# Second-norm tail and first-expert dispatch: split router logits, ScalarE scaling of the sample tile, permuted one-hot row gather

A Trainium2 kernel in raw Bass, reviewed for correctness before it was run.

## The reference

~~~python
import jax, jax.numpy as jnp
from jax import lax
import numpy as np
D_MODEL = 1024
BATCH = 1
SEQ = 256
DEPTH = 1
DEC_BATCH = 8
DEC_SEQ = 8
PAST_LEN = 2048
PAGE_SIZE = 128
W_LRU = D_MODEL
N_LRU_BLOCKS = 8
LRU_BLOCK = W_LRU // N_LRU_BLOCKS
CONV_WIDTH = 4
LRU_C = 8.0
RWKV_HEAD = 64
N_RWKV_HEADS = D_MODEL // RWKV_HEAD
W_RWKV = N_RWKV_HEADS * RWKV_HEAD
LORA_W = 64
LORA_A = 64
LORA_G = 160
RWKV_COLS = 3 * W_RWKV + LORA_W + LORA_A + LORA_G
GN_EPS = 64e-5
IN_COLS = 2 * W_LRU + RWKV_COLS + 2 * D_MODEL
N_GROUPS = 4
EXPERTS_PER_GROUP = 8
N_EXPERTS = N_GROUPS * EXPERTS_PER_GROUP
D_EXPERT = 256
TOP_K_INNER = 2
NORM_EPS = 1e-6
kernel_name = 'hawk_rwkv7_hier_moe_step'
def _rmsnorm(x, gain):
    xf = x.astype(jnp.float32)
    return xf * lax.rsqrt(jnp.mean(xf * xf, axis=-1, keepdims=True) + NORM_EPS) * gain
def _causal_conv(xa, buf, w, b):
    T = xa.shape[1]
    xp = jnp.concatenate([buf.astype(jnp.float32), xa.astype(jnp.float32)], axis=1)
    out = b + sum(w[j] * xp[:, j:j + T] for j in range(CONV_WIDTH))
    return out, xp[:, T:]
def _lin_combine(left, right):
    a_l, b_l = left
    a_r, b_r = right
    return a_l * a_r, a_r * b_l + b_r
def _rglru(x, h0, wx, bx, wa, ba, a_param, reset_first):
    B, T, _ = x.shape
    x = x.astype(jnp.float32)
    xb = x.reshape(B, T, N_LRU_BLOCKS, LRU_BLOCK)
    gate_x = jax.nn.sigmoid(jnp.einsum('btnd,nde->btne', xb, wx).reshape(B, T, W_LRU) + bx)
    gate_a = jax.nn.sigmoid(jnp.einsum('btnd,nde->btne', xb, wa).reshape(B, T, W_LRU) + ba)
    log_a = LRU_C * gate_a * jax.nn.log_sigmoid(a_param)
    a = jnp.exp(log_a)
    mult = jnp.sqrt(-jnp.expm1(2.0 * log_a))
    if reset_first:
        mult = mult.at[:, 0].set(1.0)
    bterm = x * gate_x * mult
    a_cum, b_cum = lax.associative_scan(_lin_combine, (a, bterm), axis=1)
    h = b_cum + a_cum * h0.astype(jnp.float32)[:, None]
    return h, h[:, -1]
def _wkv_scan(r, decay, k, v, aa, bb, S0):
    def step(S, inp):
        r_t, w_t, k_t, v_t, a_t, b_t = inp
        Sa = jnp.einsum('bhij,bhj->bhi', S, a_t)
        S = S * w_t[:, :, None, :] + Sa[..., None] * b_t[:, :, None, :] + v_t[..., None] * k_t[:, :, None, :]
        y = jnp.einsum('bhij,bhj->bhi', S, r_t)
        return S, y
    xs = tuple(jnp.moveaxis(z, 1, 0) for z in (r, decay, k, v, aa, bb))
    S, ys = lax.scan(step, S0, xs)
    return jnp.moveaxis(ys, 0, 1), S
def _rwkv7(P, prev, S0, mu, w0, w2, a0, a2, g2, k_k, k_a, r_k, ln_w, ln_b):
    B, T, _ = P.shape
    P = P.astype(jnp.float32)
    P_prev = jnp.concatenate([prev.astype(jnp.float32)[:, None], P[:, :-1]], axis=1)
    Pm = P + (P_prev - P) * mu
    c1, c2, c3 = W_RWKV, 2 * W_RWKV, 3 * W_RWKV
    r, k, v, xw, xa, xg = jnp.split(Pm, [c1, c2, c3, c3 + LORA_W, c3 + LORA_W + LORA_A], axis=-1)
    w_log = -jax.nn.softplus(-(w0 + jnp.tanh(xw) @ w2)) - 0.5
    decay = jnp.exp(-jnp.exp(w_log))
    a = jax.nn.sigmoid(a0 + xa @ a2)
    g = jax.nn.sigmoid(xg) @ g2
    hs = (B, T, N_RWKV_HEADS, RWKV_HEAD)
    kk = (k * k_k).reshape(hs)
    kk = kk / jnp.maximum(jnp.sqrt(jnp.sum(kk * kk, axis=-1, keepdims=True)), 1e-12)
    k = k * (1.0 + (a - 1.0) * k_a)
    rh, kh, vh, ah = r.reshape(hs), k.reshape(hs), v.reshape(hs), a.reshape(hs)
    y, S = _wkv_scan(rh, decay.reshape(hs), kh, vh, -kk, kk * ah, S0.astype(jnp.float32))
    mean = jnp.mean(y, axis=-1, keepdims=True)
    var = jnp.mean(jnp.square(y - mean), axis=-1, keepdims=True)
    yn = ((y - mean) * lax.rsqrt(var + GN_EPS)).reshape(B, T, W_RWKV) * ln_w + ln_b
    bonus = jnp.sum(rh * kh * r_k, axis=-1, keepdims=True) * vh
    out = (yn + bonus.reshape(B, T, W_RWKV)) * g
    return out, P[:, -1], S
def _hier_moe(x, rg, rgb, re, reb, wg, wu, wd):
    B, T, D = x.shape
    t = x.reshape(B * T, D)
    pg = jax.nn.softmax((t @ rg + rgb).astype(jnp.float32), axis=-1)
    p_top, g_idx = lax.top_k(pg, 1)
    le = (t @ re + reb).astype(jnp.float32).reshape(-1, N_GROUPS, EXPERTS_PER_GROUP)
    le_g = jnp.take_along_axis(le, g_idx[:, :, None], axis=1)[:, 0]
    q, e_idx = lax.top_k(jax.nn.softmax(le_g, axis=-1), TOP_K_INNER)
    q = q / jnp.sum(q, axis=-1, keepdims=True)
    w_grp = jnp.sum(jax.nn.one_hot(e_idx, EXPERTS_PER_GROUP) * q[..., None], axis=1)
    comb = (jax.nn.one_hot(g_idx[:, 0], N_GROUPS)[:, :, None] * w_grp[:, None, :] * p_top[:, :, None]).reshape(-1, N_EXPERTS)
    h = jax.nn.silu(jnp.einsum('nd,edf->nef', t, wg)) * jnp.einsum('nd,edf->nef', t, wu)
    h = h * comb[:, :, None]
    y = jnp.einsum('nef,efd->nd', h, wd)
    return y.reshape(B, T, D)
def _layer(x, conv_buf, h0, shift_prev, wkv0, reset_first, norm1, w_in, conv_w, conv_b, lru_wx, lru_bx, lru_wa, lru_ba, lru_a_param, rwkv_mu, rwkv_w0, rwkv_w2, rwkv_a0, rwkv_a2, rwkv_g2, rwkv_k_k, rwkv_k_a, rwkv_r_k, rwkv_ln_w, rwkv_ln_b, w_out, norm2, router_group, router_group_b, router_expert, router_expert_b, exp_gate, exp_up, exp_down):
    xn = _rmsnorm(x, norm1)
    proj = xn @ w_in
    s1 = W_LRU
    s2 = 2 * W_LRU
    s3 = s2 + RWKV_COLS
    s4 = s3 + D_MODEL
    lru_x, lru_y, rw, gate_lru, gate_rwkv = jnp.split(proj, [s1, s2, s3, s4], axis=-1)
    xc, new_conv = _causal_conv(lru_x, conv_buf, conv_w, conv_b)
    h, h_last = _rglru(xc, h0, lru_wx, lru_bx, lru_wa, lru_ba, lru_a_param, reset_first)
    out_lru = h * jax.nn.gelu(lru_y)
    out_rwkv, new_shift, new_wkv = _rwkv7(rw, shift_prev, wkv0, rwkv_mu, rwkv_w0, rwkv_w2, rwkv_a0, rwkv_a2, rwkv_g2, rwkv_k_k, rwkv_k_a, rwkv_r_k, rwkv_ln_w, rwkv_ln_b)
    merged = jax.nn.sigmoid(gate_lru) * out_lru + jax.nn.sigmoid(gate_rwkv) * out_rwkv
    x = x + merged @ w_out
    x = x + _hier_moe(_rmsnorm(x, norm2), router_group, router_group_b, router_expert, router_expert_b, exp_gate, exp_up, exp_down)
    return x, new_conv, h_last, new_shift, new_wkv
def setup_inputs(seed: int = 0) -> dict:
    key = jax.random.key(seed)
    ks = iter(jax.random.split(key, 64))
    f32 = jnp.float32
    def nrm(shape, scale):
        return scale * jax.random.normal(next(ks), shape, f32)
    def uni(shape, lo, hi):
        return jax.random.uniform(next(ks), shape, f32, lo, hi)
    L = DEPTH
    a_lru = uni((L, W_LRU), 0.9, 0.999) ** (1.0 / LRU_C)
    return {
        'x_prompt': nrm((BATCH, SEQ, D_MODEL), 1.0),
        'x_sample': nrm((DEC_BATCH, DEC_SEQ, D_MODEL), 1.0),
        'state_conv': nrm((L, DEC_BATCH, CONV_WIDTH - 1, W_LRU), 1.0),
        'state_lru': nrm((L, DEC_BATCH, W_LRU), 0.5),
        'state_shift': nrm((L, DEC_BATCH, RWKV_COLS), 1.0),
        'state_wkv': nrm((L, DEC_BATCH, N_RWKV_HEADS, RWKV_HEAD, RWKV_HEAD), 0.3),
        'norm1': 1.0 + nrm((L, D_MODEL), 0.05),
        'w_in': nrm((L, D_MODEL, IN_COLS), D_MODEL ** -0.5),
        'conv_w': nrm((L, CONV_WIDTH, W_LRU), CONV_WIDTH ** -0.5),
        'conv_b': nrm((L, W_LRU), 0.02),
        'lru_wx': nrm((L, N_LRU_BLOCKS, LRU_BLOCK, LRU_BLOCK), LRU_BLOCK ** -0.5),
        'lru_bx': nrm((L, W_LRU), 0.02),
        'lru_wa': nrm((L, N_LRU_BLOCKS, LRU_BLOCK, LRU_BLOCK), LRU_BLOCK ** -0.5),
        'lru_ba': nrm((L, W_LRU), 0.02),
        'lru_a_param': jnp.log(a_lru) - jnp.log1p(-a_lru),
        'rwkv_mu': uni((L, RWKV_COLS), 0.0, 1.0),
        'rwkv_w0': uni((L, W_RWKV), -6.0, 1.0),
        'rwkv_w2': nrm((L, LORA_W, W_RWKV), 0.5 * LORA_W ** -0.5),
        'rwkv_a0': nrm((L, W_RWKV), 0.1),
        'rwkv_a2': nrm((L, LORA_A, W_RWKV), 0.5 * LORA_A ** -0.5),
        'rwkv_g2': nrm((L, LORA_G, W_RWKV), LORA_G ** -0.5),
        'rwkv_k_k': 0.85 + nrm((L, W_RWKV), 0.05),
        'rwkv_k_a': 1.0 + nrm((L, W_RWKV), 0.05),
        'rwkv_r_k': nrm((L, N_RWKV_HEADS, RWKV_HEAD), 0.1),
        'rwkv_ln_w': 1.0 + nrm((L, W_RWKV), 0.05),
        'rwkv_ln_b': nrm((L, W_RWKV), 0.02),
        'w_out': nrm((L, D_MODEL, D_MODEL), D_MODEL ** -0.5),
        'norm2': 1.0 + nrm((L, D_MODEL), 0.05),
        'router_group': nrm((L, D_MODEL, N_GROUPS), D_MODEL ** -0.5),
        'router_group_b': nrm((L, N_GROUPS), 0.01),
        'router_expert': nrm((L, D_MODEL, N_EXPERTS), D_MODEL ** -0.5),
        'router_expert_b': nrm((L, N_EXPERTS), 0.01),
        'exp_gate': nrm((L, N_EXPERTS, D_MODEL, D_EXPERT), D_MODEL ** -0.5),
        'exp_up': nrm((L, N_EXPERTS, D_MODEL, D_EXPERT), D_MODEL ** -0.5),
        'exp_down': nrm((L, N_EXPERTS, D_EXPERT, D_MODEL), D_EXPERT ** -0.5),
        'final_norm': 1.0 + nrm((D_MODEL,), 0.05),
    }
def reference(x_prompt, x_sample, state_conv, state_lru, state_shift, state_wkv, norm1, w_in, conv_w, conv_b, lru_wx, lru_bx, lru_wa, lru_ba, lru_a_param, rwkv_mu, rwkv_w0, rwkv_w2, rwkv_a0, rwkv_a2, rwkv_g2, rwkv_k_k, rwkv_k_a, rwkv_r_k, rwkv_ln_w, rwkv_ln_b, w_out, norm2, router_group, router_group_b, router_expert, router_expert_b, exp_gate, exp_up, exp_down, final_norm):
    f32 = jnp.float32
    hp = x_prompt
    hs = x_sample
    conv_p, lru_p, shift_p, wkv_p = [], [], [], []
    conv_s, lru_s, shift_s, wkv_s = [], [], [], []
    for l in range(DEPTH):
        lp = (norm1[l], w_in[l], conv_w[l], conv_b[l], lru_wx[l], lru_bx[l], lru_wa[l], lru_ba[l], lru_a_param[l], rwkv_mu[l], rwkv_w0[l], rwkv_w2[l], rwkv_a0[l], rwkv_a2[l], rwkv_g2[l], rwkv_k_k[l], rwkv_k_a[l], rwkv_r_k[l], rwkv_ln_w[l], rwkv_ln_b[l], w_out[l], norm2[l], router_group[l], router_group_b[l], router_expert[l], router_expert_b[l], exp_gate[l], exp_up[l], exp_down[l])
        hp, c, h, s, w = _layer(hp, jnp.zeros((BATCH, CONV_WIDTH - 1, W_LRU), f32), jnp.zeros((BATCH, W_LRU), f32), jnp.zeros((BATCH, RWKV_COLS), f32), jnp.zeros((BATCH, N_RWKV_HEADS, RWKV_HEAD, RWKV_HEAD), f32), True, *lp)
        conv_p.append(c)
        lru_p.append(h)
        shift_p.append(s)
        wkv_p.append(w)
        hs, c, h, s, w = _layer(hs, state_conv[l], state_lru[l], state_shift[l], state_wkv[l], False, *lp)
        conv_s.append(c)
        lru_s.append(h)
        shift_s.append(s)
        wkv_s.append(w)
    y_prompt = _rmsnorm(hp, final_norm)
    y_sample = _rmsnorm(hs, final_norm)
    return (y_prompt, y_sample, jnp.stack(conv_p), jnp.stack(lru_p), jnp.stack(shift_p), jnp.stack(wkv_p), jnp.stack(conv_s), jnp.stack(lru_s), jnp.stack(shift_s), jnp.stack(wkv_s))
_drawn_inputs = setup_inputs
def setup_inputs(seed=0):
    import zlib
    import numpy as np
    out = dict(_drawn_inputs(seed))
    spreads = {}
    factors = {'lru_bx': 8.0,
     'lru_ba': 8.0,
     'router_group_b': 4.088,
     'router_expert_b': 3.698,
     'rwkv_ln_b': 5.541}
    for name, (base, spread) in spreads.items():
        noise = np.random.default_rng([zlib.crc32(name.encode()), seed]).standard_normal(out[name].shape)
        drawn = base * np.exp(spread * noise) if base else spread * noise
        out[name] = __import__('jax').numpy.asarray(drawn.astype(out[name].dtype))
    for name, factor in factors.items():
        out[name] = (out[name] * factor).astype(out[name].dtype)
    return out
~~~

## The kernel before

This version passed the check below.

Parts that the change does not touch are left out, as marked.

~~~python
from contextlib import ExitStack
import concourse.bass as bass
from concourse import mybir
F32 = mybir.dt.float32
I32 = mybir.dt.int32
U32 = mybir.dt.uint32
ALU = mybir.AluOpType
ACT = mybir.ActivationFunctionType
AX = mybir.AxisListType
P = 128
D = 1024
KC = D // P
NPROMPT = 256
NB, TB = 8, 8
NSAMPLE = NB * TB
N = NPROMPT + NSAMPLE
TILES = [(0, 128), (128, 128), (256, 64)]
HEAD = 64
PAIRS = 8
CH = 64
NCH = NPROMPT // CH
BLK = 32
RWKV = 3 * D + 64 + 64 + 160
NMU = 27
GN_EPS = 64e-5
EPS = 1e-6
E_M05 = 0.6065306597126334
NG, NE_G, NE, DE = 4, 8, 32, 256
CAP = 64
NOV = (2 * N) // (CAP + 1)
QROWS = 512
RING = 6
EMPTY = 4096
COL = {"lx": 0, "ly": D, "r": 2 * D, "k": 3 * D, "v": 4 * D, "gl": 2 * D + RWKV, "gr": 3 * D + RWKV}
NEXT = ("zw", "r", "za", "k", "v", "ss", "lx")
TURN = [("ly", "a"), ("zw", "a"), ("za", "a"), ("bon", "a"), ("r", "a"), ("k", "a"), ("v", "a"), ("gl", "a"),
# ... lines 37 to 48 left out
AHEAD = Products([(n, dict(TURN)[n]) for n in ("r", "zw", "za", "k", "v", "ss", "lx")], [])
FULL = Products(TURN, AHEAD.order)
ROWS = [(4 * g, 4 * g + 4) for g in range(6)] + [(24, 26), (26, 27)]
OWN = [x for x in TURN if x[0] not in NEXT]
LAST = Products(OWN[:2] + [(f"rows{g}", "a") for g in range(6)] + OWN[2:3] + [("rows6", "a"), ("rows7", "a")] + OWN[3:], AHEAD.order)
VEC = {"conv_w": 0, "conv_b": 32, "lru_bx": 40, "lru_ba": 48, "a_param": 56, "w0": 64, "a0": 72,
       "k_k": 80, "k_a": 88, "r_k": 96, "ln_w": 104, "ln_b": 112, "norm1": 120}
VECTORS = [("norm1", "norm1"), ("w0", "rwkv_w0"), ("a0", "rwkv_a0"), ("lru_bx", "lru_bx"), ("lru_ba", "lru_ba"),
           ("a_param", "lru_a_param"), ("k_k", "rwkv_k_k"), ("conv_w", "conv_w"), ("conv_b", "conv_b"),
           ("k_a", "rwkv_k_a"), ("r_k", "rwkv_r_k"), ("ln_w", "rwkv_ln_w"), ("ln_b", "rwkv_ln_b")]
CONST = {}
# ... lines 60 to 65 left out
NCONST = _at
NFIRST = CONST["blk"][0]
def make_consts():
# ... lines 69 to 90 left out
    put("m0", np.tile(1.0 - start, (P, 1)))
    put("m1", np.tile(start * 1.0, (P, 1)))
# ... lines 93 to 96 left out
    put("e64", np.tile(np.arange(NE) * CAP + 1, (P, 1)))
    put("g4", np.tile(NG - np.arange(NG), (P, 1)))
    put("g8", np.tile(NE_G - np.arange(NE_G), (P, 1)))
    put("j9", np.tile(np.arange(NOV), (P, 1)))
    put("misc", np.tile([[-0.5 * E_M05, GN_EPS, EPS, 1.0]], (P, 1)))
    put("j64", np.tile(np.arange(CAP) + 1, (P, 1)))
    put("k64", np.tile(np.arange(NE + NOV + 1) * CAP + 0.5, (P, 1)))
# ... lines 104 to 118 left out
DVE_AHEAD = 29
DVE_LRU, DVE_TAIL = 4, 5
DVE_PER = 57
def hawk_rwkv7_moe(nc, a, o):
    ctx = ExitStack()
    with ctx:
        def sb(name, shape, dt=F32):
            return ctx.enter_context(nc.sbuf_tensor(name, shape, dt))
        sems = {}
        def S(name):
            if name not in sems:
                sems[name] = ctx.enter_context(nc.semaphore("s_" + name))
            return sems[name]
        bank = [ctx.enter_context(nc.psum_tensor(f"bank{j}", [P, 512], F32)) for j in range(8)]
# ... lines 133 to 140 left out
        NROWS = NMU + 2 * KC
# ... lines 142 to 206 left out
        X, AK = part(5, BLK), part(5, CH)
        W, W5 = part(5, BLK // 2), part(4, BLK)
        TM = part(960)
        UV = part(10, HEAD)
# ... lines 211 to 260 left out
        ONE_HOT, ON_CHIP = 2, 2
# ... lines 262 to 292 left out
        LAST_OF = {buf(e): e for e in range(NE)}
# ... lines 294 to 316 left out
        OH = [wkv[:, 6656 + 96 * q:6752 + 96 * q].rearrange("p (t g e) -> p t g e", t=3, g=NG) for q in range(2)]
# ... lines 318 to 330 left out
        xn2d = nc.dram_tensor("xn2d", (N, D), F32, kind="Internal").ap()
        ybuf = nc.dram_tensor("ybuf", (2 * QROWS, D), F32, kind="Internal").ap()
# ... lines 333 to 579 left out
        def _(pe):
# ... lines 581 to 595 left out
            def states():
# ... lines 597 to 599 left out
                for c in range(NMU):
                    w = min(P, RWKV - c * P)
                    tr(bank[1][0:w, 8 * c:8 * c + 8], shrows[:, c * P:c * P + w], ident[0:8, 0:8])
                tr(bank[2][:, 256:256 + NMU + KC], murows[0:NMU + KC, :], ident[0:NMU + KC, 0:NMU + KC]).then_inc(S("vecT"), 1)
            pe.wait_ge(S("xnT"), 6)
            for j, (n, w) in enumerate((("lx", 128), ("ly", 128), ("gl", 32))):
# ... lines 606 to 615 left out
            def room(L, i, name):
# ... lines 617 to 620 left out
                if j >= 0:
                    e, n = L.taken(i, j)
                    pe.wait_ge(S("taken_" + e), n)
            def proj(L, i, name, p, k0=0, k1=KC, needs=None):
                if k0 == 0:
                    room(L, i, name)
# ... lines 627 to 645 left out
            def turn(i, first, last):
                L = LAST if last else FULL
# ... lines 648 to 665 left out
                for j in range(2):
# ... lines 667 to 672 left out
                    tr(b[:, 384:512], vm[:, 128 - c0:256 - c0], ident)
                    tr(b[:, 256:384], ar[:, 0, c0:c0 + 128], ident).then_inc(S("tm_ps"), 1)
                def samples():
                    pe.wait_ge(S("am"), i * 3 + 3)
# ... lines 677 to 769 left out
                pe.wait_ge(S("w_gr"), i * 16 + 16)
                def gate(k0, k1, needs=None):
                    for k in range(k0, k1):
                        if needs and k == k1 - 1:
# ... lines 774 to 795 left out
                def from_state(c):
# ... lines 797 to 800 left out
                    mm(bank[6][:, 128 * (c // 2):128 * (c // 2) + 128], pt[:, w:w + 2 * CH], St, start=False, stop=True,
                       skip_group_check=True).then_inc(S("u_ps"), 1)
                    mm(bank[5][:, 128 * c:128 * c + 128], ident, St, start=True, stop=False, skip_group_check=True)
                    mm(bank[3][:, cols], St, ar[:, 1, cols], start=(c == 1), stop=False, skip_group_check=True)
                def to_state(c):
# ... lines 806 to 808 left out
                    mm(bank[5][:, 128 * c:128 * c + 128], TM[:, 384 * j + 128 * e:384 * j + 128 * e + 128],
                       UV[:, n:n + 2, :].rearrange("p h v -> p (h v)"), start=(c == 0), stop=True, skip_group_check=True)                        .then_inc(S("st_ps"), 1)
                def inside(c):
                    j, e = c // 2, c % 2
# ... lines 813 to 839 left out
                q.then_inc(S("y_ps"), 1)
                def lx(k0, k1):
                    for k in range(k0, k1):
                        q = mm(tpbank(L, "lx"), wbuf["lx"][:, k, :], xnT[:, k, :], start=(k == 0), stop=(k == KC - 1))
# ... lines 844 to 880 left out
            turn(PAIRS - 1, False, True)
            def out(t, k0, k1):
                t0, n = TILES[t]
                for k in range(k0, k1):
# ... lines 885 to 895 left out
                if k1 == KC or t == 2:
                    q.then_inc(S("wo_ps"), 1)
            def x2(t):
                n = TILES[t][1]
                pe.wait_ge(S("x1r"), t + 1)
                if t == 2:
                    pe.wait_ge(S("xn2T"), 3)
                    for c in range(4):
                        q = tr(bank[7][:, c * P:c * P + P], x1h[:, c * P:c * P + P], ident)
                    q.then_inc(S("x2T_ps"), 1)
                    return
                for j in range(2):
                    if t:
                        pe.wait_ge(S("xn2T"), 2 * t + j - 1)
                    for c in range(4):
                        d = (4 * j + c) * P
                        q = tr(bank[0 if j else 7][:, c * P:c * P + n], x1[0:n, t, d:d + P], ident[0:n, 0:n])
                    q.then_inc(S("x2T_ps"), 1)
            def both_halves(n_sq):
                pe.wait_ge(S("sumsq"), n_sq)
                for h in range(2):
                    q = mm(bank[1][at64(h), 0:1], C("i64"), rowst[:, 2:3], start=True, stop=True)
                q.then_inc(S("sum2"), 1)
            ob = [bank[j] for j in (0, 3, 4, 6, 2)]
            pe.wait_ge(S("sout"), PAIRS)
            out(0, 0, KC)
            for c in range(KC):
                q = tr(bank[1 if c < 4 else 5][0:36, 128 * (c % 4):128 * (c % 4) + 128], lastL[:, c, :], ident)
            q.then_inc(S("rowL_ps"), 1)
            out(1, 0, KC)
            def logits(t):
                t0, n = TILES[t]
                pe.wait_ge(S("xn2T"), min(2 * t + 2, 5))
                for k in range(KC):
                    for r in ([slice(0, P)] if t < 2 else [at64(0), at64(1)]):
                        q = mm(bank[4 if t == 2 else 5][r, 64 * t:64 * t + NG + NE], xn2T[:, k, t0:t0 + n], rw[:, k, :], start=(k == 0), stop=(k == KC - 1))
                return q
            x2(0)
            out(2, 0, 4)
            x2(1)
            pe.wait_ge(S("rowP_c"), 1)
            pe.wait_ge(S("rw_n"), 1)
            logits(0)
            out(2, 4, KC)
            logits(1).then_inc(S("lg_ps"), 1)
            x2(2)
            both_halves(6)
            logits(2).then_inc(S("lg_ps"), 1)
            unread(bank[2][:], 5)
            pe.wait_ge(S("Mk"), 1)
            ones, tri = C("ones"), C("tri")
            mm(bank[6][:, 0:64], tri, Mk[:, 0:2, :], start=True, stop=False, skip_group_check=True)
            for h in range(2):
                mm(bank[6][at64(h), 64:96], tri[0:64, 0:64], Mk[0:64, 2, :], start=False, stop=False, skip_group_check=True)
            mm(bank[6][:, 32:128], ones, Mk[:, 0, None, :].broadcast_to([P, 3, NE]), start=False, stop=False, skip_group_check=True)
            mm(bank[6][:, 64:128], ones, Mk[:, 1, None, :].broadcast_to([P, 2, NE]), start=False, stop=False, skip_group_check=True)
            mm(bank[6][:, 96:128], ones[0:64, :], Mk[0:64, 2, :], start=False, stop=True, skip_group_check=True).then_inc(S("cnt_ps"), 1)
            unread(bank[2][:], 1)
            pe.wait_ge(S("disp"), 1)
            for h in range(2):
                b, c = bank[3 if h else 0], slice(512 * h, 512 * h + 512)
                for t in range(2):
                    mm(b[:], disp[:, t].rearrange("p e s -> p (e s)"), xn2[:, t, c], start=(t == 0), stop=False)
                mm(b[:], disp[at64(h), 2].rearrange("p e s -> p (e s)"), xn2h[at64(h), :], start=False, stop=True).then_inc(S("rows_ps"), 1)
            pe.wait_ge(S("rows_c"), 2)
            for k in range(KC):
                c = P * (k % 4)
                q = tr(bank[1 if k < 4 else 4][:, c:c + P], xg01[:, k:D:KC], ident)
                if k % 4 == 3:
                    q.then_inc(S("gT_ps"), 1)
            def places():
                pe.wait_ge(S("hot"), 1)
                for c in range(6):
                    n = TILES[c % 3][1]
                    for x in range(2):
                        q = mm(bank[1][at64(x), 0:NE + NOV], cell[0:n, c, :], which[0:n, c, :], start=(c == 0), stop=(c == 5),
                               skip_group_check=True)
                q.then_inc(S("idx_ps"), 1)
            def T(b, src, top):
                r = at64(1 if top else 0)
                for k in range(KC):
                    q = tr(b[:, CAP * k:CAP * k + CAP], src[:, k:D:KC], ident[r, r])
                return q
            def GU(b, xT, w, e=None):
                for k in range(KC):
                    if e is not None and k % 4 == 0:
                        pe.wait_ge(S("gT"), e // 2 * 2 + 1 + k // 4)
                    for f in range(2):
                        q = mm(b[64 * f:64 * f + 64, 0:256], xT[:, k, :], gate_up(w, k)[:, :, 128 * f:128 * f + 128],
                               start=(k == 0), stop=(k == KC - 1))
                return q
            def DN(b, w):
                for j in range(2):
                    for d in range(2):
                        q = mm(b[64 * d:64 * d + 64, :], hT[:, 64 * j:64 * j + 64], down(w, j, d), start=(j == 0), stop=(j == 1))
                return q
            def landed(e, what):
                if e == RING:
# ... lines 994 to 1008 left out
            def turn_h(e):
                pe.wait_ge(S("h"), e + 1)
                tr(bank[4][:, 0:128], hh, ident).then_inc(S("hT_ps"), 1)
            def dn(e):
                pe.wait_ge(S("hT"), e + 1)
# ... lines 1014 to 1072 left out
            with pe.If(n_ov > 0):
                with pe.Fori(0, NOV) as j:
# ... lines 1075 to 1083 left out
                    pe.wait_ge(S("h"), j + (NE + 1))
                    tr(bank[3][:, 256:384], hh, ident).then_inc(S("hT_ps"), 1)
                    pe.wait_ge(S("hT"), j + (NE + 1))
                    mm(bank[6][:, 0:128], ident, ident, start=True, stop=True)
# ... lines 1088 to 1094 left out
        def _(act):
            A = nc.scalar.activation
# ... lines 1097 to 1106 left out
            for t, (_, n) in enumerate(TILES):
                act.wait_ge(S(f"x_in{t}"), 16)
                A(xn[0:n, t, :], xt[0:n, t, :], ACT.Square, accum_out=rowst[0:n, t:t + 1]).then_inc(S("sumsq"), 1)
                act.wait_ge(S("sumsq"), t + 1)
                A(rowst[0:n, 3 + t:4 + t], rowst[0:n, t:t + 1], ACT.Sqrt, bias=misc[0:n, 2:3], scale=1.0 / D).then_inc(S("rms"), 1)
            act.wait_ge(S("vecc"), 1)
            A(lst[:, 0, :], vT[:, VEC["a_param"]:VEC["a_param"] + 8], ACT.Abs).then_inc(S("lsa"), 1)
            act.wait_ge(S("lsa"), 1)
            A(lst[:, 1, :], lst[:, 0, :], ACT.Exp, scale=-1.0).then_inc(S("lsa"), 1)
            act.wait_ge(S("lsa"), 2)
            A(lst[:, 2, :], lst[:, 1, :], ACT.Ln, bias=misc[:, 3:4]).then_inc(S("lsa"), 1)
            for j, (n, w) in enumerate((("r", 128), ("k", 128), ("v", 32))):
                act.wait_ge(S("pre_mm"), j + 1)
                act.wait_ge(S("zeroed"), 3)
                A(pad1[n][0:w, 1:257], bank[5 + j][0:w, 0:256], ACT.Copy)
                A(seq(pad1[n], 257, 1, 1, 9)[0:w], s88(bank[5 + j][0:w, 256:N]), ACT.Copy).then_inc(S("pre_c"), 1)
            act.wait_ge(S("pre_mix"), 1)
            A(lw[0:64, 0, :], lw[0:64, 0, :], ACT.Tanh)
            A(lw[:, 1, :], lw[:, 1, :], ACT.Tanh, scale=0.5)
            A(lw[0:32, 2, :], lw[0:32, 2, :], ACT.Tanh, scale=0.5).then_inc(S("lwt"), 1)
            def evac_pad(L, i, name, buf, pad):
                tp_ready(act, L, i, name)
                A(buf[:, pad:pad + 256], tpbank(L, name)[:, 0:256], ACT.Copy)
                A(seq(buf, pad + 256, pad, pad, pad + TB), s88(tpbank(L, name)[:, 256:N]), ACT.Copy).then_inc(S("taken_a"), 1)
            def evac_mix(L, i, p, n):
                act.wait_ge(S("mixed"), p * 3 + (1 + "rkv".index(n)))
                evac_pad(L, i, n, pad1[n], 1)
            def decay(L, i, p):
# ... lines 1135 to 1137 left out
                A(ex[:, 0:256].rearrange("p (u c) -> p u c", c=CH)[:, :, 1:CH], wsh[:, 0:256].rearrange("p (u c) -> p u c", c=CH)[:, :, 0:CH - 1],
                  ACT.Exp, scale=-0.5 * E_M05)
                A(s88(ex[:, 256:N])[:, :, 1:TB], s88(wsh[:, 256:N])[:, :, 0:TB - 1], ACT.Exp, scale=-0.5 * E_M05).then_inc(S("dec"), 1)
            def rate_in(L, i, p):
                tp_ready(act, L, i, "zw")
                if L is AHEAD:
                    act.wait_ge(S("dve_pre"), 9)
                A(tw[:], tpbank(L, "zw"), ACT.Tanh, bias=half[:, bass.ds(p, 1)], scale=0.5).then_inc(S("taken_a"), 1)
            def rate(L, i, p):
                tp_ready(act, L, i, "za")
                A(ta[:], tpbank(L, "za"), ACT.Tanh, bias=half[:, bass.ds(p + 8, 1)], scale=0.5).then_inc(S("taken_a"), 1)
            def key(p):
                act.wait_ge(S("mixed"), p * 3 + 5)
                A(kk2[:], km[:], ACT.Square, scale=vT[:, bass.ds(p + VEC["k_k"], 1)]).then_inc(S("kk2"), 1)
            def rows(L, i, g):
                c0, w = P * ROWS[g][0], min(P * ROWS[g][1], RWKV) - P * ROWS[g][0]
                tp_ready(act, L, i, f"rows{g}")
                dst = rowP[0][:, c0:c0 + w] if g < 5 else rowP[1][:, c0 - NROW0:c0 - NROW0 + w]
                A(dst, bank[L.bank(f"rows{g}")][0:9, 0:w], ACT.Copy).then_inc(S("taken_a"), 1)
            def norm(L, i):
                taken(act, L, i, "ss")
                A(nrm[:], nrm[:], ACT.Sqrt).then_inc(S("nrm"), 1)
            def turn(i, first, last):
                L = LAST if last else FULL
# ... lines 1162 to 1164 left out
                A(ysq[:], tpbank(L, "ly"), ACT.Square)
                A(ysb[:], tpbank(L, "ly"), ACT.Copy).then_inc(S("taken_a"), 1)
                if not last:
                    rate_in(L, i, i + 1)
                    rate(L, i, i + 1)
                for j in range(2):
                    if j:
                        tp_ready(act, L, i, "bon")
                        A(bsum, tpbank(L, "bon"), ACT.Copy).then_inc(S("taken_a"), 1)
                    b = bank[5 + j]
                    act.wait_ge(S("tm_ps"), i * 3 + (j + 1))
# ... lines 1176 to 1185 left out
                act.wait_ge(S("s0t"), i + 1)
                A(s0T[:], bank[4][:].rearrange("p (b v) -> p b v", b=NB), ACT.Copy).then_inc(S("s0c"), 1)
                act.wait_ge(S("akv"), i + 1)
                A(AK[:], bank[5][:, 0:N].rearrange("p (u c) -> p u c", u=5), ACT.Copy).then_inc(S("akv_c"), 1)
                act.wait_ge(S("u_gelu"), i + 1)
                A(tu[:], tu[:], ACT.Tanh, scale=0.7978845608028654).then_inc(S("tu"), 1)
                if last:
                    for g in range(6):
# ... lines 1194 to 1200 left out
                tp_ready(act, L, i, "gl")
                A(tgl[:], tpbank(L, "gl"), ACT.Tanh, scale=0.5).then_inc(S("taken_a"), 1)
                if last:
                    rows(L, i, 6)
# ... lines 1205 to 1209 left out
                tp_ready(act, L, i, "gx")
                A(tgx[:], tpbank(L, "gx"), ACT.Tanh, bias=half[:, bass.ds(i + 16, 1)], scale=0.5).then_inc(S("taken_a"), 1)
                tp_ready(act, L, i, "ga")
                A(tga[:], tpbank(L, "ga"), ACT.Tanh, bias=half[:, bass.ds(i + 24, 1)], scale=0.5).then_inc(S("taken_a"), 1)
                taken(act, L, i, "ga")
                A(la[:], tga[:], ACT.Exp, bias=ls4[:, bass.ds(i, 1)], scale=ls4[:, bass.ds(i, 1)])
                A(lth[:], tga[:], ACT.Tanh, bias=ls4[:, bass.ds(i, 1)], scale=ls4[:, bass.ds(i, 1)]).then_inc(S("la"), 1)
                def u_copy(c):
                    j, e = c // 2, c % 2
                    act.wait_ge(S("u_ps"), i * NCH + c + 1)
                    A(UV[at64(e), 4 * j + 2 * e:4 * j + 2 * e + 2, :],
                      bank[6][at64(e), 128 * j:128 * j + 128].rearrange("p (h v) -> p h v", h=2), ACT.Copy).then_inc(S("uv"), 1)
                if not last:
                    norm(L, i)
                u_copy(0)
                act.wait_ge(S("pu_ps"), i + 1)
                A(pt[:, pt_at[3]:pt_at[3] + 2 * CH], bank[4][:, 192:N], ACT.Copy)
                A(pt[:, 0:3 * CH], bank[4][:, 0:192], ACT.Copy).then_inc(S("pu"), 1)
                u_copy(1)
                act.wait_ge(S("sm_ps"), i + 1)
                A(ysm[:].rearrange("p x b t -> p b x t"), bank[7][:, 0:128].rearrange("p (b x t) -> p b x t", b=NB, x=2),
                  ACT.Copy).then_inc(S("ysm"), 1)
                u_copy(2)
                act.wait_ge(S("us_ps"), i + 1)
# ... lines 1234 to 1237 left out
                tp_ready(act, L, i, "gr")
                A(tgr[:], tpbank(L, "gr"), ACT.Tanh, scale=0.5).then_inc(S("taken_a"), 1)
                act.wait_ge(S("m2"), i + 1)
                A(lm[:], lm[:], ACT.Sqrt).then_inc(S("lm"), 1)
# ... lines 1242 to 1250 left out
                for h in range(2):
                    A(so_p[at64(h), :], bank[4][at64(h), at64(h)], ACT.Copy)
                A(so_s[:], bank[7][:].rearrange("p (b c) -> p b c", b=4), ACT.Copy).then_inc(S("sout"), 1)
                tp_ready(act, L, i, "var")
                A(gns[:], tpbank(L, "var"), ACT.Sqrt, bias=misc[:, 1:2]).then_inc(S("taken_a"), 1)
# ... lines 1256 to 1276 left out
            def square(t, ready):
                n = TILES[t][1]
                act.wait_ge(S(ready), t + 1)
                if t == 2:
                    A(xn2h, x1h, ACT.Square, accum_out=rowst[:, 2:3]).then_inc(S("sumsq"), 1)
                else:
                    A(xn2[0:n, t, :], x1[0:n, t, :], ACT.Square, accum_out=rowst[0:n, t:t + 1]).then_inc(S("sumsq"), 1)
            def root(t, k):
                n = TILES[t][1]
                if t == 2:
                    act.wait_ge(S("sum2"), k)
                    A(rowst[:, 5:6], bank[1][:, 0:1], ACT.Sqrt, bias=misc[:, 2:3], scale=1.0 / D).then_inc(S("rms"), 1)
                    return
                act.wait_ge(S("sumsq"), 3 * k + t + 1)
                A(rowst[0:n, 3 + t:4 + t], rowst[0:n, t:t + 1], ACT.Sqrt, bias=misc[0:n, 2:3], scale=1.0 / D).then_inc(S("rms"), 1)
            def cols(t):
                t0, n = TILES[t]
                if t == 2:
                    act.wait_ge(S("x2T_ps"), 5)
                    A(xn2T[:, :, t0:N].rearrange("p (h c) t -> p c h t", h=2), bank[7][:].rearrange("p (c h t) -> p c h t", c=4, h=2),
                      ACT.Copy).then_inc(S("xn2T"), 1)
                    return
                for j in range(2):
                    act.wait_ge(S("x2T_ps"), 2 * t + j + 1)
                    A(xn2T[:, 4 * j:4 * j + 4, t0:t0 + n],
                      bank[0 if j else 7][:].rearrange("p (c t) -> p c t", c=4)[:, :, 0:n], ACT.Copy).then_inc(S("xn2T"), 1)
            square(0, "x1r")
            root(0, 1)
            act.wait_ge(S("rowL_ps"), 1)
            A(rowL[0], bank[1][0:36, :], ACT.Copy)
            A(rowL[1], bank[5][0:36, :], ACT.Copy).then_inc(S("rowP_c"), 1)
            act.wait_ge(S("rowP_c"), 1)
            for h in range(2):
                c = slice(512 * h, 512 * h + 512)
                for dst, src in ((o["conv_p"][0, 0][:, c], rowL[h][0:3, :]), (o["conv_s"][0].rearrange("b j d -> (b j) d")[:, c], rowL[h][3:27, :]),
                                 (o["lru_p"][0][:, c], rowL[h][27:28, :]), (o["lru_s"][0][:, c], rowL[h][28:36, :])):
                    act.dma_start(dst, src).then_inc(S("rows_out"), 16)
            square(1, "x1r")
            root(1, 1)
            cols(0)
            cols(1)
            square(2, "x1r")
            cols(2)
            root(2, 1)
            for t in range(2):
                act.wait_ge(S("xn2"), t + 1)
                act.dma_start(xn2d[t * P:t * P + P, :], xn2[:, t, :]).then_inc(S("xn2d"), 16)
            act.wait_ge(S("xn2"), 3)
            for h in range(2):
                act.dma_start(xn2d[NPROMPT:N, 512 * h:512 * h + 512], xn2h[at64(h), :]).then_inc(S("xn2d"), 16)
            act.wait_ge(S("dexp"), 1)
            A(dg[:], dg[:], ACT.Exp).then_inc(S("gexp"), 1)
            act.wait_ge(S("dexp"), 2)
            A(r1[:, :, 7:8], r1[:, :, 6:7], ACT.Exp).then_inc(S("gexp"), 1)
            for j in range(2):
                act.wait_ge(S("rows_ps"), j + 1)
                A(xg01[:, 512 * j:512 * j + 512], bank[3 if j else 0][:], ACT.Copy).then_inc(S("rows_c"), 1)
            for e in range(NE):
                act.wait_ge(S("gu"), e + 1)
                if e:
                    act.wait_ge(S("h"), e)
                A(th, bank[2 + e % 2][:, 0:128], ACT.Tanh, scale=0.5).then_inc(S("th"), 1)
                if e:
                    act.wait_ge(S("dn"), e)
                act.wait_ge(S("hT_ps"), e + 1)
                A(hT, bank[4][:, 0:128], ACT.Copy).then_inc(S("hT"), 1)
                if e in (14, 16):
                    part = (e - 14) // 2
                    act.wait_ge(S("late_ps"), 3 + part)
                    A(fnb[:, 512 * part:512 * part + 512], bank[5][:], ACT.Copy).then_inc(S("late"), 1)
                if e == NE - 2:
                    act.wait_ge(S("late"), 4)
                    for h in range(2):
                        A(fnh[at64(h), :], fnb[at64(h), 512 * h:512 * h + 512], ACT.Copy).then_inc(S("late"), 1)
            act.wait_ge(S("ov"), 1)
            n_ov = act.value_load(ovi[0:1, NOV:NOV + 1], min_val=0, max_val=NOV)
            with act.If(n_ov > 0):
                with act.Fori(0, NOV) as j:
                    act.wait_ge(S("gu"), j + (NE + 1))
                    A(th, bank[3][:, 0:128], ACT.Tanh, scale=0.5).then_inc(S("th"), 1)
                    act.wait_ge(S("hT_ps"), j + (NE + 1))
                    A(hT, bank[3][:, 256:384], ACT.Copy).then_inc(S("hT"), 1)
            A(warm[:], misc[:, 3:4], ACT.Sqrt)
            for t in range(3):
# ... lines 1361 to 1365 left out
        def _(dve):
            TT, TS, STT, CP = nc.vector.tensor_tensor, nc.vector.tensor_scalar, nc.vector.scalar_tensor_tensor, nc.vector.tensor_copy
            MS = nc.vector.memset
            MUL, ADD, SUB, MAX, MIN = ALU.mult, ALU.add, ALU.subtract, ALU.max, ALU.min
# ... lines 1370 to 1380 left out
            def by_row(t):
                n = TILES[t][1]
                dve.wait_ge(S("rms"), t + 1)
                ch.step(nc.vector.reciprocal(rowst[0:n, 6 + t:7 + t], rowst[0:n, 3 + t:4 + t]))
                TS(rstd[0:n, t, 0:n], ident[0:n, 0:n], rowst[0:n, 6 + t:7 + t], None, MUL).then_inc(S("xn"), 1)
            def by_column(j):
                t, (t0, n) = j // 2, TILES[j // 2]
# ... lines 1388 to 1431 left out
            for j in range(3):
                q = CP(rowst[:, 9 + j:10 + j], misc[:, 3:4])
                q.then_inc(S("mixed" if j else "pre_mix"), 1)
            CP(rowst[:, 8:9], misc[:, 3:4]).then_inc(S("mixed"), 1)
            dve.wait_ge(S("lwt"), 1)
            ch.go(TS(lw[:, 1, :], lw[:, 1, :], 0.5, 0.5, MUL, ADD))
            TS(lw[0:32, 2, :], lw[0:32, 2, :], 0.5, 0.5, MUL, ADD).then_inc(S("lw"), 1)
            def mixed(ch, L, i, p, n, out):
                taken(dve, L, i, n)
# ... lines 1441 to 1444 left out
            def decays(ch, L, i):
                taken(dve, L, i, "zw")
                ch.step(TS(tw[:], tw[:], 1.0, None, ADD))
                nc.vector.tensor_tensor_scan(wsh[:], C("m0"), tw[:], 0.0, MUL, ADD).then_inc(S("cum"), 1)
            def rates(ch, L, i, p):
                taken(dve, L, i, "za")
# ... lines 1451 to 1458 left out
            def norm2(L, i):
                tp_ready(dve, L, i, "ss")
                TS(nrm[:], tpbank(L, "ss"), 1e-24, None, MAX).then_inc(S("taken_d"), 1)
            def operands(ch, p, part):
                if part == 0:
# ... lines 1464 to 1499 left out
            def turn(i, first, last):
                L = LAST if last else FULL
# ... lines 1502 to 1529 left out
                dve.wait_ge(S("lvY"), i * 6 + 1)
                nc.vector.transpose(X[:], Y[:]).then_inc(S("lvX"), 1)
                taken(dve, L, i, "ly")
                step(TS(ysq[:], ysq[:], 0.044715, 1.0, MUL, ADD))
# ... lines 1534 to 1539 left out
                def level_x(k):
# ... lines 1541 to 1544 left out
                    if k < 4:
                        nc.vector.transpose(Y[:, 0:n, :], X[:, 0:n, :]).then_inc(S("lvY"), 1)
                        return
                    for e in range(2):
# ... lines 1549 to 1606 left out
                step(STT(lm[:], lth[:], -2.0, lm[:], MUL, MUL))
                TS(lm[:], lm[:], 1e-34, None, MAX).then_inc(S("m2"), 1)
                if not last:
                    scaled(ch, i + 1)
# ... lines 1611 to 1649 left out
            mixed(ch, AHEAD, 0, 0, "r", rm)
            decays(ch, AHEAD, 0)
            mixed(ch, AHEAD, 0, 0, "k", km)
            key(ch, 0)
            rates(ch, AHEAD, 0, 0)
            mixed(ch, AHEAD, 0, 0, "v", vm)
            norm2(AHEAD, 0)
            scaled(ch, 0)
            operands(ch, 0, 0)
            operands(ch, 0, 1)
            totals(ch)
            assert ch.n == DVE_AHEAD, ch.n
            turn(0, True, False)
            with dve.Fori(1, PAIRS - 1) as i:
                turn(i, False, False)
            turn(PAIRS - 1, False, True)
            lru_end(LAST, PAIRS - 1, PAIRS - 1)
            tail = Chain(dve, S("dve_tail"), PAIRS - 1, DVE_TAIL)
            for part in range(3):
                gn_end(tail, LAST, PAIRS - 1, PAIRS - 1, part)
            ch = Chain(dve, S("dve_rt"))
            go, step = ch.go, ch.step
            EQ, GE, GT, LE = ALU.is_equal, ALU.is_ge, ALU.is_gt, ALU.is_le
            RED = nc.vector.tensor_reduce
            ob = [bank[j] for j in (0, 3, 4, 6, 2)]
            dve.wait_ge(S("x1_in"), 16 * 3)
            def inverse(t):
                n = P if t == 2 else TILES[t][1]
                step(nc.vector.reciprocal(rowst[0:n, 6 + t:7 + t], rowst[0:n, 3 + t:4 + t]))
            def plain(t):
                dst, x = (xn2h, x1h) if t == 2 else (xn2[:, t, :], x1[:, t, :])
                TS(dst, x, rowst[:, 6 + t:7 + t], None, MUL).then_inc(S("xn2"), 1)
            def scale(t, gains, sem):
                x = x1h if t == 2 else x1[:, t, :]
                STT(x, x, rowst[:, 6 + t:7 + t], gains, MUL, MUL).then_inc(S(sem), 1)
            def logits(t):
                step(STT(lg[:, t, :], bank[4 if t == 2 else 5][:, 64 * t:64 * t + NG + NE], rowst[:, 6 + t:7 + t], rb[:], MUL, ADD))
            dve.wait_ge(S("rt_in"), 16 * 6)
            TT(rw[:], rw[:], muT[:, NMU:, None].broadcast_to([P, KC, NG + NE]), MUL).then_inc(S("rw_n"), 1)
            for t in range(3):
                dve.wait_ge(S("wo_ps"), t + 1 if t < 2 else 4)
                for h in range(2 if t < 2 else 1):
                    c = slice(512 * h, 512 * h + 512)
                    x = x1[:, t, c] if t < 2 else x1h
                    q = TT(x, x, ob[2 * t + h][:], ADD)
                q.then_inc(S("x1r"), 1)
                if t == 2:
                    dve.wait_ge(S("lg_ps"), 1)
                    logits(0)
                    logits(1)
                dve.wait_ge(S("rms"), 4 + t)
                inverse(t)
                plain(t)
            dve.wait_ge(S("lg_ps"), 2)
            logits(2)
            def col(j):
                return r1[:, :, j:j + 1]
            def first_max(x, m, pref, cnd, out, n):
                step(RED(col(m), x, AX.X, MAX))
                step(TT(cnd, x, col(m).broadcast_to([P, 3, n]), EQ))
                step(TT(cnd, cnd, pref[:, None, :].broadcast_to([P, 3, n]), MUL))
                step(RED(col(m + 10), cnd, AX.X, MAX))
                step(TT(out, cnd, col(m + 10).broadcast_to([P, 3, n]), EQ))
            first_max(lg[:, :, 0:NG], 0, C("g4"), cg[:], ohg[:], NG)
            step(TT(le[:], lg[:, :, NG:].rearrange("p t (g e) -> p t e g", g=NG), ohg[:, :, None, :].broadcast_to([P, 3, NE_G, NG]),
                    MUL))
            step(RED(leg[:], le[:], AX.X, ADD))
            first_max(leg[:], 1, C("g8"), cand[:], oh[0][:], NE_G)
            step(STT(leg[:], oh[0][:], -3e38, leg[:], MUL, ADD))
            first_max(leg[:], 2, C("g8"), cand[:], oh[1][:], NE_G)
            step(TT(cand[:], oh[0][:], oh[1][:], ADD))
            TT(Mk[:].rearrange("p t (g e) -> p t g e", g=NG), ohg[:, :, :, None].broadcast_to([P, 3, NG, NE_G]),
               cand[:, :, None, :].broadcast_to([P, 3, NG, NE_G]), MUL).then_inc(S("Mk"), 1)
            TT(dg[:], lg[:, :, 0:NG], col(0).broadcast_to([P, 3, NG]), SUB).then_inc(S("dexp"), 1)
            TT(col(6), col(2), col(1), SUB).then_inc(S("dexp"), 1)
            for q in range(2):
                go(TT(OH[q], ohg[:, :, :, None].broadcast_to([P, 3, NG, NE_G]),
                      oh[q][:, :, None, :].broadcast_to([P, 3, NG, NE_G]), MUL))
            dve.wait_ge(S("Mk"), 1)
            dve.wait_ge(S("cnt_ps"), 1)
            first = sl6[:].rearrange("p (t e) -> p t e", t=3)
            step(STT(first, bank[6][:, 0:96].rearrange("p (t e) -> p t e", t=3)[:, :, 0:ONE_HOT], 1.0, Mk[:, :, 0:ONE_HOT], ADD, MUL))
            TT(disp, first[:, :, :, None].broadcast_to([P, 3, ONE_HOT, CAP]),
               C("j64")[:, None, None, :].broadcast_to([P, 3, ONE_HOT, CAP]), EQ).then_inc(S("disp"), 1)
            go(CP(slot[:], bank[6][:, 0:96].rearrange("p (t e) -> p t e", t=3)))
            go(STT(sl2, bank[6][:, 0:96].rearrange("p (t e) -> p t e", t=3)[:, :, NE - ON_CHIP:], 1.0, Mk[:, :, NE - ON_CHIP:], ADD, MUL))
# ... lines 1736 to 1743 left out
            OH_S = le[:].rearrange("p t e g -> p t (e g)")
# ... lines 1745 to 1874 left out
_INS = ['x_prompt', 'x_sample', 'state_conv', 'state_lru', 'state_shift', 'state_wkv', 'norm1', 'w_in', 'conv_w', 'conv_b',
# ... lines 1876 to 1878 left out
_OUTS = [("y_p", (1, 256, 1024)), ("y_s", (8, 8, 1024)), ("conv_p", (1, 1, 3, 1024)), ("lru_p", (1, 1, 1024)),
         ("shift_p", (1, 1, 3360)), ("wkv_p", (1, 1, 16, 64, 64)), ("conv_s", (1, 8, 3, 1024)), ("lru_s", (1, 8, 1024)),
         ("shift_s", (1, 8, 3360)), ("wkv_s", (1, 8, 16, 64, 64))]
def kernel(**inputs):
# ... lines 1883 to 1891 left out
    for name, x in given.items():
        arrays[f"in_{name}"] = x
        ins[name] = nc.dram_tensor(f"in_{name}", x.shape, _mybir.dt.from_np(x.dtype), kind="ExternalInput").ap()
    for name, shape in _OUTS:
        outs[name] = nc.dram_tensor(f"out_{name}", shape, _mybir.dt.float32, kind="ExternalOutput").ap()
# ... lines 1897 to 1900 left out
~~~

## The change

The change shortens the path from the second RMS norm to the first two experts. The second tile's router logits are split around the sample tile's transposes. The normalised sample tile is produced on ScalarE with a per-partition scale, so VectorE can go straight on to routing. The one-hot matmuls now write gathered rows in the k-major column order that the transposes need, so those read contiguous blocks and start after half of the rows are evacuated.

~~~diff
--- before.py
+++ after.py
@@ -922,12 +922,12 @@
             for c in range(KC):
                 q = tr(bank[1 if c < 4 else 5][0:36, 128 * (c % 4):128 * (c % 4) + 128], lastL[:, c, :], ident)
             q.then_inc(S("rowL_ps"), 1)
             out(1, 0, KC)
-            def logits(t):
+            def logits(t, k0=0, k1=KC):
                 t0, n = TILES[t]
                 pe.wait_ge(S("xn2T"), min(2 * t + 2, 5))
-                for k in range(KC):
+                for k in range(k0, k1):
                     for r in ([slice(0, P)] if t < 2 else [at64(0), at64(1)]):
                         q = mm(bank[4 if t == 2 else 5][r, 64 * t:64 * t + NG + NE], xn2T[:, k, t0:t0 + n], rw[:, k, :], start=(k == 0), stop=(k == KC - 1))
                 return q
             x2(0)
@@ -936,10 +936,11 @@
             pe.wait_ge(S("rowP_c"), 1)
             pe.wait_ge(S("rw_n"), 1)
             logits(0)
             out(2, 4, KC)
-            logits(1).then_inc(S("lg_ps"), 1)
+            logits(1, 0, 4)
             x2(2)
+            logits(1, 4, KC).then_inc(S("lg_ps"), 1)
             both_halves(6)
             logits(2).then_inc(S("lg_ps"), 1)
             unread(bank[2][:], 5)
             pe.wait_ge(S("Mk"), 1)
@@ -951,17 +952,24 @@
             mm(bank[6][:, 64:128], ones, Mk[:, 1, None, :].broadcast_to([P, 2, NE]), start=False, stop=False, skip_group_check=True)
             mm(bank[6][:, 96:128], ones[0:64, :], Mk[0:64, 2, :], start=False, stop=True, skip_group_check=True).then_inc(S("cnt_ps"), 1)
             unread(bank[2][:], 1)
             pe.wait_ge(S("disp"), 1)
+            pe.wait_ge(S("xn2"), 3)
             for h in range(2):
-                b, c = bank[3 if h else 0], slice(512 * h, 512 * h + 512)
+                b = bank[3 if h else 0][:].rearrange("s (k q) -> s k q", k=4)
                 for t in range(2):
-                    mm(b[:], disp[:, t].rearrange("p e s -> p (e s)"), xn2[:, t, c], start=(t == 0), stop=False)
-                mm(b[:], disp[at64(h), 2].rearrange("p e s -> p (e s)"), xn2h[at64(h), :], start=False, stop=True).then_inc(S("rows_ps"), 1)
-            pe.wait_ge(S("rows_c"), 2)
+                    mm(b, disp[:, t].rearrange("p e s -> p (e s)"), xn2[:, t, :].rearrange("p (q k) -> p k q", k=KC)[:, 4 * h:4 * h + 4, :],
+                       start=(t == 0), stop=False, skip_group_check=True)
+                for g in range(2):
+                    q = mm(b[:, :, at64(g)], disp[at64(g), 2].rearrange("p e s -> p (e s)"),
+                           xn2h[at64(g), :].rearrange("p (q k) -> p k q", k=KC)[:, 4 * h:4 * h + 4, :],
+                           start=False, stop=True, skip_group_check=True)
+                q.then_inc(S("rows_ps"), 1)
             for k in range(KC):
                 c = P * (k % 4)
-                q = tr(bank[1 if k < 4 else 4][:, c:c + P], xg01[:, k:D:KC], ident)
+                if k % 4 == 0:
+                    pe.wait_ge(S("rows_c"), k // 4 + 1)
+                q = tr(bank[1 if k < 4 else 4][:, c:c + P], xg01[:, P * k:P * k + P], ident)
                 if k % 4 == 3:
                     q.then_inc(S("gT_ps"), 1)
             def places():
                 pe.wait_ge(S("hot"), 1)
@@ -1320,8 +1328,10 @@
             root(2, 1)
             for t in range(2):
                 act.wait_ge(S("xn2"), t + 1)
                 act.dma_start(xn2d[t * P:t * P + P, :], xn2[:, t, :]).then_inc(S("xn2d"), 16)
+            act.wait_ge(S("rstd2"), 1)
+            A(xn2h, x1h, ACT.Copy, scale=rowst[:, 8:9]).then_inc(S("xn2"), 1)
             act.wait_ge(S("xn2"), 3)
             for h in range(2):
                 act.dma_start(xn2d[NPROMPT:N, 512 * h:512 * h + 512], xn2h[at64(h), :]).then_inc(S("xn2d"), 16)
             act.wait_ge(S("dexp"), 1)
@@ -1676,10 +1686,9 @@
             def inverse(t):
                 n = P if t == 2 else TILES[t][1]
                 step(nc.vector.reciprocal(rowst[0:n, 6 + t:7 + t], rowst[0:n, 3 + t:4 + t]))
             def plain(t):
-                dst, x = (xn2h, x1h) if t == 2 else (xn2[:, t, :], x1[:, t, :])
-                TS(dst, x, rowst[:, 6 + t:7 + t], None, MUL).then_inc(S("xn2"), 1)
+                TS(xn2[:, t, :], x1[:, t, :], rowst[:, 6 + t:7 + t], None, MUL).then_inc(S("xn2"), 1)
             def scale(t, gains, sem):
                 x = x1h if t == 2 else x1[:, t, :]
                 STT(x, x, rowst[:, 6 + t:7 + t], gains, MUL, MUL).then_inc(S(sem), 1)
             def logits(t):
@@ -1697,10 +1706,14 @@
                     dve.wait_ge(S("lg_ps"), 1)
                     logits(0)
                     logits(1)
                 dve.wait_ge(S("rms"), 4 + t)
-                inverse(t)
-                plain(t)
+                if t < 2:
+                    inverse(t)
+                    plain(t)
+                else:
+                    nc.vector.reciprocal(rowst[:, 8:9], rowst[:, 5:6]).then_inc(S("rstd2"), 1)
+                    dve.wait_ge(S("rstd2"), 1)
             dve.wait_ge(S("lg_ps"), 2)
             logits(2)
             def col(j):
                 return r1[:, :, j:j + 1]
~~~

## The check

The check is the build for the chip, then a run in the instruction-level simulator with its race detector on. The run must end, and the outputs must be finite and agree with the reference within bounds. The ways it can end:

A. it passes
B. a data race: two accesses to the same memory (SBUF, PSUM or DRAM) that nothing orders, a PSUM bank conflict among them
C. a semaphore race: a wait that different increments can meet, or an increment or clear that is not ordered with a wait and can change what the wait sees
D. deadlock or hang: instructions wait on each other for ever, whether the build finds the cycle, the simulator stops, or the run times out
E. NaN or inf turns up in an output or on the way
F. wrong values: finite, but they differ from the reference by more than the check allows
G. a read of memory that was never written or still holds another tile's data, or an access out of bounds
H. the build refuses the kernel: no space, an operand or instruction that the hardware rules do not allow, or a check of the builder such as low-precision accumulation
I. the chip stops the program with an error

## The review, before the run

**Column permutation.** In bank h, `b[s, kk, q]` receives column `8q + 4h + kk` of `xn2`. ScalarE copies it to `xg01[:, 512h + 128kk + q]`. The new transpose slice `xg01[:, P*k:P*k+P]` therefore holds columns `8q + k`, the set that `xg01[:, k:D:KC]` selected before.

For the sample tile, `xn2h[at64(g)]` holds columns `512g + c`. With `c = 8q' + k`, the global q is `64g + q'`, which is exactly `b[:, :, at64(g)]`. Both halves now feed both banks, as this order requires. `disp[at64(g), 2]` is valid on both halves because `logits(2)` fills both, and the old code used both.

**Accumulation.** The `t=0` matmul has `start=True` and covers all 512 columns. `t=1` adds over all of them. The two `g` matmuls add to disjoint strided halves with `start=False`, so nothing clears the bits midway. Moving counts are 512 and 256, within one bank, and output shapes match.

**Split logits.** `logits(1, 0, 4)` leaves a group open in bank 5 while `x2(2)` transposes into bank 7. The zero region is one bank, so the partial sum survives. `start` and `stop` still fall on k=0 and k=7. VectorE reads bank 5 only after `lg_ps` 1, which is now attached to the second half.

**Deadlock over the reorder.** `x2(2)` needs `x1r` 3, which VectorE issues before it waits for `lg_ps` 1. `both_halves(6)` needs `square(2)`, which needs only `x1r` 3. The chain then runs `sum2`, `rms` 6, the reciprocal, `rstd2`, the ScalarE copy, `xn2` 3. No step waits on a later one.

**Semaphore `xn2`.** It has two VectorE increments and one ScalarE increment. ScalarE waits for 1 and 2 before its own, so that increment cannot stand in for a VectorE one. The new PE wait for 3 needs all three. `xn2d` still totals 64.

**`xn2h`, `x1h`, `rowst[:, 8:9]`.** ScalarE's earlier Square junk in `xn2h` is ordered before the new Copy through `sumsq`, `sum2` and `root`. `x1h` is complete at `x1r` 3. `rstd2` orders the reciprocal before both the ScalarE scale read and VectorE's `logits(2)`. A later rewrite of `x1h` or `rowst` for the final norm follows the expert results, which follow `xn2` 3.

**Half-by-half transposes.** k=0..3 read `xg01[:, 0:512]` after `rows_c` 1; k=4..7 read the rest after `rows_c` 2. They write banks 1 and 4, only bank 1 while ScalarE may still read bank 3. The next write to bank 3 follows the wait for `rows_c` 2.

**Build.** A per-partition `scale` operand is already used with Square. ScalarE's scale accepts a `[128,1]` pointer, and Copy is present in every table set. The strided moving and output patterns have at most three dimensions.

**Numerics.** The same fp32 product is computed on another engine. The logits path still uses `rowst`, so expert choice does not move.

**Least trust.** The back-to-back `g=0` and `g=1` matmuls use row tiles 0–63 and 64–127 and write the same bank and quadrants. The Trainium skill's PSUM page says different row tiles may not access one bank at the same time. Previously each half had its own bank. The instructions sit in one in-order PE stream and write disjoint columns, so an instruction-level race check should accept them, but on silicon this pair needs a closer look.

A smaller doubt is that one `ch.step` leaves the `dve_rt` count. The visible waits on that chain are VectorE's own, but omitted lines could hold a fixed number.

Chances: A 78%, B 6%, C 2%, D 3%, E 1%, F 4%, G 1%, H 4%, I 1%.

Forecast: A

## The result

The version failed with a data race.

~~~text
PsumBankConflict: PSUM bank conflict (core 0): PE WRITE(bank0) and the earlier PE WRITE(bank0) both use PSUM bank 0, partitions 0-31, and nothing orders them: the earlier instruction is PE instruction #2882 and engine PE is only synchronized with PE instructions through #2878. PSUM collision: two Tensor Engine matmuls from different row tiles (stationary operands at SBUF partitions 0 and 64, tiling mode 64x128) write the same PSUM bank quadrant (partitions 0-127 and 0-127) without ordering. The PE array runs different row tiles of one tiling mode concurrently; on trn2 this is NRT error 1004 (PSUM_COLLISION) at 4 or more fp32 columns per matmul and silently wrong sums at 1-2 columns. Order the two with a semaphore wait, or put them on different banks. (neuron-cc's scheduler fences such pairs, in a pass concourse does not run; Tile serializes the accesses to each PSUM bank.)
Prior Instruction I-2348 :  PE Matmult out=[dt.float32@bank0_set:[[512, 128], [128, 4], [1, 64]]] in=[dt.float32@wkv_set+5120:[[6848, 64], [1, 4], [8, 64]], dt.float32@wkv_set+2816:[[6848, 64], [1, 128]]] start_tensor_calc=False stop_tensor_calc=True tile_size=(64, 128) tile_position=(0, 0) 
Current Instruction I-2349 :  PE Matmult out=[dt.float32@bank0_set+64:[[512, 128], [128, 4], [1, 64]]] in=[dt.float32@wkv_set+443392:[[6848, 64], [1, 4], [8, 64]], dt.float32@wkv_set+441088:[[6848, 64], [1, 128]]] start_tensor_calc=False stop_tensor_calc=True tile_size=(64, 128) tile_position=(64, 0)  update:S[s_rows_ps]++1
~~~

## The repair

A later version passed the same check. Against the failing version:

~~~diff
--- before.py
+++ after.py
@@ -950,26 +950,27 @@
                 mm(bank[6][at64(h), 64:96], tri[0:64, 0:64], Mk[0:64, 2, :], start=False, stop=False, skip_group_check=True)
             mm(bank[6][:, 32:128], ones, Mk[:, 0, None, :].broadcast_to([P, 3, NE]), start=False, stop=False, skip_group_check=True)
             mm(bank[6][:, 64:128], ones, Mk[:, 1, None, :].broadcast_to([P, 2, NE]), start=False, stop=False, skip_group_check=True)
             mm(bank[6][:, 96:128], ones[0:64, :], Mk[0:64, 2, :], start=False, stop=True, skip_group_check=True).then_inc(S("cnt_ps"), 1)
             unread(bank[2][:], 1)
             pe.wait_ge(S("disp"), 1)
             pe.wait_ge(S("xn2"), 3)
             for h in range(2):
                 b = bank[3 if h else 0][:].rearrange("s (k q) -> s k q", k=4)
-                for t in range(2):
-                    mm(b, disp[:, t].rearrange("p e s -> p (e s)"), xn2[:, t, :].rearrange("p (q k) -> p k q", k=KC)[:, 4 * h:4 * h + 4, :],
-                       start=(t == 0), stop=False, skip_group_check=True)
                 for g in range(2):
+                    mm(b, disp[:, g].rearrange("p e s -> p (e s)"), xn2[:, g, :].rearrange("p (q k) -> p k q", k=KC)[:, 4 * h:4 * h + 4, :],
+                       start=(g == 0), stop=False, skip_group_check=True)
+                    if g:
+                        pe.wait_ge(S("rows_g0"), h + 1)
                     q = mm(b[:, :, at64(g)], disp[at64(g), 2].rearrange("p e s -> p (e s)"),
                            xn2h[at64(g), :].rearrange("p (q k) -> p k q", k=KC)[:, 4 * h:4 * h + 4, :],
-                           start=False, stop=True, skip_group_check=True)
-                q.then_inc(S("rows_ps"), 1)
+                           start=False, stop=(g == 1), skip_group_check=True)
+                    q.then_inc(S("rows_ps" if g else "rows_g0"), 1)
             for k in range(KC):
                 c = P * (k % 4)
                 if k % 4 == 0:
                     pe.wait_ge(S("rows_c"), k // 4 + 1)
                 q = tr(bank[1 if k < 4 else 4][:, c:c + P], xg01[:, P * k:P * k + P], ident)
                 if k % 4 == 3:
                     q.then_inc(S("gT_ps"), 1)
             def places():
                 pe.wait_ge(S("hot"), 1)
~~~

## Why

**The lines.** In the failing version each trip of `for h in range(2):` fixes one bank with `b = bank[3 if h else 0][:].rearrange("s (k q) -> s k q", k=4)`. It ends with `for g in range(2):`, whose body is one 64-row matmul that reads `disp[at64(g), 2]` and `xn2h[at64(g), :]`. The contraction rows are partitions 0-63 for g=0 and 64-127 for g=1. The two matmuls are therefore different row tiles of the array, and both write all 128 output partitions of the same bank.

**The message read against the code.** I-2348 has `tile_position=(0, 0)` and output `bank0_set`. I-2349 has `tile_position=(64, 0)`, output `bank0_set+64` and `update:S[s_rows_ps]++1`. A partition of the set holds 6848 elements, and 64 × 6848 = 438272. Adding 5120 gives 443392 and adding 2816 gives 441088, the two offsets printed for I-2349. So the pair is g=0 and g=1 of trip h=0, the trip that uses bank 0.

**Why nothing orders them.** No wait stands between the two calls. The tool says PE is synchronised with its own work only through #2878, while the earlier matmul is #2882. That fits the `disp` wait before the loop: the bank 6 matmul that carries `cnt_ps`, then VectorE, then `disp`. After it come the `unread` call, t=0, t=1 and g=0, which makes four if `unread(bank[2][:], 1)` issues one instruction and waits are not counted. Its body is left out.

Program order is no substitute. The array runs row tiles of one tiling mode concurrently, and the Trainium skill's TensorE page puts their starts about 4 ns apart. Disjoint columns do not help either, since the clash is over the bank and the 32-partition quadrant.

**Why the version before passed.** There, trip h used only `disp[at64(h), 2]`, so bank 0 received row tile 0 and bank 3 received row tile 64. The new column order needs both halves of the sample tile in each bank, and that created the pair.

**The repair.** The cure is `pe.wait_ge(S("rows_g0"), h + 1)` together with the increment of `rows_g0` on the g=0 matmul. The increment sits on the matmul itself, so it marks completion, and g=1 cannot start while g=0 is writing. There is one increment per trip, and the waits are for 1 and 2, so the counts match. This really separates the writes and does not merely quiet the checker.

Folding the `t` loop into `g` places the full-height matmul for tile 1 between the two 64-row ones. That gives PE work before the wait. Accumulation stays right: tile 0 still comes first with `start=True` over the whole bank, and everything later adds. `stop=(g == 1)` is bookkeeping. The split logits, the ScalarE scaling with `rstd2`, the permuted columns and the half-by-half `rows_c` waits are untouched by the repair, and the repaired version passed with them.

**Not settled.** Trip h=1 has the same pair in bank 3, but the run stopped at bank 0. Whether the reordering alone, without the wait, would satisfy the check or the chip was not run.

## On a chip

Yes, harm is to be expected. The Trainium skill's PSUM page reports, as measured, that writes from different row tiles of one tiling mode into one bank and quadrant raise error 1004 at 4 or more fp32 columns per matmul, and these write 256 each; the tool message says the same. This kernel itself was not run on a chip.

## The review in hindsight

The review named the cause and then forecast A, with only 6% on B. Its "Least trust" paragraph identifies "the back-to-back `g=0` and `g=1` matmuls", their row tiles 0–63 and 64–127, the shared bank, the rule against it, and the fact that "Previously each half had its own bank".

The step that went wrong is: "The instructions sit in one in-order PE stream and write disjoint columns, so an instruction-level race check should accept them". That assumed, unchecked, that issue order on one engine counts as ordering and that the race detector would not model row tiles. The rule just named is about simultaneous access to a bank, so neither column ranges nor in-order issue answers it.

The code settles the matter before any run. The stationary operands are `disp[at64(0), 2]` and `disp[at64(1), 2]`, the output `b[:, :, at64(g)]` spans all 128 partitions of one bank in both cases, and no `pe.wait_ge` lies between the calls. The pair of 64-row matmuls nearby, `mm(bank[6][at64(h), 64:96], tri[0:64, 0:64], ...)`, read the same rows in both trips and differ only in output partitions. They are column tiles and no precedent for two row tiles.

The parts judged safe (the permutation, the split logits, the semaphore counts and, apart from the `stop` of the g=0 matmul, the accumulation flags) are borne out by the repaired version, which keeps them and passes.

## What to carry to other kernels

When a change makes matmuls with fewer than 128 contraction rows share an output bank, list for each the start partition of its stationary operand and the bank and quadrants it writes. Two different row tiles of one tiling mode in one bank and quadrant need to be ordered, for example by a semaphore wait on the first one's completion or an explicit drain between them, or kept apart, for example in separate banks or quadrants; disjoint columns and program order on the PE do not protect them. Suspect it above all where operand halves that each had their own bank are now accumulated into one.
